# A change to a kernel

A Trainium2 kernel in raw Bass. Each change is traced through the code before it is run; then its result is given, and at the end why.

## The inputs

From the reference program:

~~~python
D_MODEL = 1024
BATCH = 1
SEQ = 256
DEPTH = 1
EPS = 1e-6
NEG = -1e30
A_HEADS = 8
A_KV_HEADS = 2
A_HEAD_DIM = 64
WINDOW = 128
BLOCK = 128
N_BUCKETS = 32
MAX_DISTANCE = 128
B_HEADS = 8
Q_LORA = 384
KV_LORA = 256
NOPE_DIM = 64
ROPE_DIM = 32
V_DIM = 64
ROPE_THETA = 10000.0
A_WIDTH = A_HEADS * A_HEAD_DIM
B_WIDTH = B_HEADS * V_DIM
MIX_WIDTH = A_WIDTH + B_WIDTH
IN_SPLITS = (A_WIDTH, A_KV_HEADS * A_HEAD_DIM, A_KV_HEADS * A_HEAD_DIM, Q_LORA, KV_LORA, ROPE_DIM)
IN_WIDTH = sum(IN_SPLITS)
N_EXPERTS = 16
EXPERT_FF = 1024
CAPACITY_FACTOR = 2
DEPTH_2 = 2
N_MIXERS = 2
S5_GROUP = 16
S5_GROUPS = D_MODEL // S5_GROUP
S5_STATE = 64
S5_CHUNK = 128
DT_MIN = 1e-3
DT_MAX = 1e-1
FOX_HEADS = 16
FOX_HEAD_DIM = D_MODEL // FOX_HEADS
Q_BLOCK = 128
FGATE_B_LO = 2.0
FGATE_B_HI = 6.0
D_FF = 2816
CONV_W = 3
N_S5 = (DEPTH_2 + 1) // 2
N_FOX = DEPTH_2 // 2
_drawn_inputs = setup_inputs
def setup_inputs(seed=0):
    out = dict(first_inputs(seed))
    for name, value in second_inputs(seed + 1).items():
        if name != "x":
            out[name + "_2"] = value
    return out
def setup_inputs(seed=0):
    import zlib
    import numpy as np
    out = dict(_drawn_inputs(seed))
    spreads = {}
    factors = {'a_sink': 8.0,
     'norm_g_2': 8.0,
     'ada_b_2': 5.599,
     's5_lam_re_2': 64.0,
     's5_lam_im_2': 64.0,
     's5_log_dt_2': 64.0,
     's5_b_re_2': 64.0,
     's5_b_im_2': 64.0,
     's5_c_re_2': 64.0,
     's5_c_im_2': 64.0,
     'ffn_conv_b_2': 8.0,
     'final_g_2': 32.78}
    for name, (base, spread) in spreads.items():
        noise = np.random.default_rng([zlib.crc32(name.encode()), seed]).standard_normal(out[name].shape)
        drawn = base * np.exp(spread * noise) if base else spread * noise
        out[name] = __import__('jax').numpy.asarray(drawn.astype(out[name].dtype))
    for name, factor in factors.items():
        out[name] = (out[name] * factor).astype(out[name].dtype)
    return out
~~~

## The kernel

This version passes the check below. Parts that the changes do not touch are left out, as marked.

~~~python
from contextlib import ExitStack
import concourse.bass as bass
import numpy as np
from concourse import mybir
F32 = mybir.dt.float32
I32 = mybir.dt.int32
F32R = mybir.dt.float32r
ALU = mybir.AluOpType
ACT = mybir.ActivationFunctionType
AX = mybir.AxisListType
ds = bass.ds
P = 128
D = 1024
T = 256
# ... lines 15 to 38 left out
SL = 4
# ... lines 40 to 59 left out
CONST = {"ident": (0, 128), "anti": (128, 128), "mask": (256, 256), "sel4": (512, 32), "sel1": (544, 1),
         "slot": (545, 128), "rope": (673, 64), "onehot": (737, LINE), "inv13": (737 + LINE, 13),
         "inv24": (750 + LINE, 24), "half2": (774 + LINE, 2), "mask2": (776 + LINE, 2), "mask8": (778 + LINE, 8),
         "mask16": (786 + LINE, 16), "sel64": (802 + LINE, 64), "all": (0, 866 + LINE)}
def constants():
# ... lines 65 to 69 left out
    part("ident")[p, p] = 1
# ... lines 71 to 74 left out
    part("slot")[:] = (p % 32)[None, :]
# ... lines 76 to 91 left out
    part("mask8")[p, p // 16] = 1
    part("mask16")[p, p % 16] = 1
    part("sel64")[p, p % 64] = 1
    part("inv24")[:] = np.float32([1 / NOPE] * 8 + [1 / ROPE] * 8 + [1 / NOPE] * 8)
    return k
def weight_plan():
    order, slot_of, nth, before, high_slot = [], {}, {}, {}, {}
    uses, holds, at = [0] * SLOTS, [None] * SLOTS, 0
    def load(name, n=1, times=1, apart=False, to=None):
        nonlocal at
        at = at if to is None else to
        first = sum(k[0] == name for k in order)
        for i in range(first, first + n):
            order.append((name, i))
            slot_of[name, i], nth[name, i], before[name, i] = at, uses[at], [holds[at]]
            holds[at] = (name, i)
            uses[at] += times
            at = (at + 1) % SLOTS
            if apart:
                high_slot[name, i] = at
                before[name, i].append(holds[at])
                holds[at] = (name, i)
                at = (at + 1) % SLOTS
    for first in (4, 2, 0):
        load("w_in", 1, apart=True, to=first)
    uses[1::2] = [1] * 3
    load("qkvb", 2, to=4)
# ... lines 119 to 127 stand in the diff
    load("ada", 2, to=2)
    load("expert", 4, NE, to=0)
    uses[slot_of["expert", SLOTS - 1]] -= 1
    load("s5", 2, apart=True, to=4)
    load("ada", 8, to=2)
    load("s5", 1, apart=True, to=4)
    load("ada", 2, to=0)
    load("s5", 1, apart=True, to=2)
    load("ada", 2, to=0)
    load("s5", 1, apart=True, to=0)
    load("s5", 1, apart=True, to=4)
    load("up0", 2, NF // 2, to=2)
    load("down0", 2, NF // 2, to=0)
    load("fox", 1, apart=True, to=4)
    load("fox", 1, apart=True, to=2)
    for first in (0, 4, 2, 0):
        load("fox", 1, apart=True, to=first)
    load("fox", 1, apart=True, to=4)
    load("fox", 1, apart=True, to=2)
    load("up1", 2, NF // 2, to=0)
    load("down1", 2, NF // 2, to=4)
    return order, slot_of, nth, before, high_slot
def released(name, i):
    if name == "w_in":
        return "z_mm", 2 * (i + 1)
    if name == "ada":
        return "ada_mm", i + 1
# ... lines 155 to 169 left out
def build(nc, x, cons, cols, rows, relb, wrt, wff, bf16z, w_in, w_qb, w_kvb, w_o, w_gate, w_up, w_down, ada_w,
          s5_in, s5_glu, s5_out, braw, craw, fox_in, fox_out, up0, dn0, up1, dn1, final_g, out):
    order, slot_of, nth_of, before, high_slot = weight_plan()
    line_dram = nc.dram_tensor("bias_line", [AH, BANK], F32).ap()
    gate_dram = nc.dram_tensor("forget_sums", [FH, T], F32).ap()
    with ExitStack() as ctx:
# ... lines 176 to 178 left out
        def S(name):
            if name not in sems:
                sems[name] = ctx.enter_context(nc.semaphore(name))
            return sems[name]
        ps = ctx.enter_context(nc.psum_tensor("ps", [P, 8, BANK], F32))
# ... lines 184 to 193 left out
        kc = sb("kc", [P, CONST["all"][1]])
# ... lines 195 to 220 left out
        def K(name, rows_=P):
            a, n = CONST[name]
            return kc[0:rows_, a:a + n]
# ... lines 224 to 233 left out
        ident = K("ident")
# ... lines 235 to 319 left out
        to = Bt_[:, 0:1024].rearrange("p (s k q j) -> p s k q j", s=2, k=2, q=4)
# ... lines 321 to 336 left out
        fg = kc[:, CONST["mask"][0]:CONST["mask"][0] + D]
# ... lines 338 to 394 left out
        filled_sem = [S(f"slot{i}_filled") for i in range(SLOTS)]
        N_PARAMS = 6
        IDENT = CONST["ident"][1]
# ... lines 398 to 405 left out
        class Chain:
            def __init__(self, eng, name):
                self.eng, self.sem, self.n, self.i, self.per, self.m = eng, S(name), 0, None, 0, 0
            def __call__(self, ins):
                ins.then_inc(self.sem, 1)
                if self.i is None:
# ... lines 412 to 416 left out
            def mark(self, ins):
                ins.then_inc(self.sem, 1)
                if self.i is None:
# ... lines 420 to 433 left out
        def _(sp):
# ... lines 435 to 442 left out
            def load(s, n, src):
                sp.dma_start(ring[:, s, 0:n], src).then_inc(filled_sem[s], 16)
# ... lines 445 to 447 left out
            def expert(e, j):
                load(slot_of["expert", j], SLOT, block(expert_src[j // 2], e * 2 + j % 2))
            def ffn_tiles(k, i, first):
                for b in range(2):
                    for name, n, src, parts in ((f"up{k}", 2048, (up0, up1)[k], ("up_low",)),
                                                (f"down{k}", 1024, (dn0, dn1)[k], ("down_low",))):
                        if first:
# ... lines 455 to 459 left out
                        load(s, n, src[ds(i * 2 + b, 1)].rearrange("a p n -> p (a n)"))
            for name, i in order:
# ... lines 462 to 467 left out
                elif name == "ada":
                    load(begin(name, i), SLOT, block(ada_w, i))
                elif name == "qkvb":
                    load(begin(name, i), (3 * 768, 2 * 1024)[i], (w_qb, w_kvb)[i])
                elif name == "w_o":
                    load(begin(name, i), SLOT, block(w_o, i))
# ... lines 474 to 482 left out
                            expert(1, j)
                        with sp.Fori(2, NE) as e:
                            for j in range(SLOTS):
                                sp.wait_ge(S("expert_mm"), e * SLOTS + (j + 1 - SLOTS))
                                expert(e, j)
                elif name == "s5":
                    load(begin(name, i), SLOT, block((s5_in, s5_glu, s5_out)[i // 2], i % 2))
                elif name == "up0" and i == 0:
                    ffn_tiles(0, 0, True)
                    with sp.Fori(1, NF // 2) as i2:
                        ffn_tiles(0, i2, False)
                elif name == "fox":
                    load(begin(name, i), SLOT, block(fox_in, i) if i < 6 else block(fox_out, i - 6))
                elif name == "up1" and i == 0:
                    ffn_tiles(1, 0, True)
                    with sp.Fori(1, NF // 2) as i2:
                        ffn_tiles(1, i2, False)
            for t in range(NT):
                sp.wait_ge(S("final"), t + 1)
                sp.dma_start(out[0, t * P:(t + 1) * P, :], XN[:, t, :]).then_inc(S("out_written"), 16)
            sp.wait_ge(S("out_written"), 16 * NT)
        @block.tensor
        def _(pe):
            def filled(name, i, more=0):
                s = slot_of[name, i]
                pe.wait_ge(filled_sem[s], filled_at(name, i, more))
# ... lines 509 to 514 stand in the diff
                    pe.wait_ge(S("xn_first1"), max(1, k))
                for c in range(NC):
                    if c == NC // 2:
                        pe.wait_ge(S("xn_normed"), k + 1)
                        if k != 1:
                            pe.wait_ge(S("xn_normed1"), max(1, k))
                    for t in range(NT):
                        last = pe.transpose(ps[:, c // 2, (c % 2) * T + t * P:(c % 2) * T + t * P + P],
                                            XN[:, t, c * P:c * P + P], ident)
                    if c % 2:
                        last.then_inc(S("xn_turned"), 1)
            def ht_ready(k):
                pe.wait_ge(S("ht_act"), k + 1)
                pe.wait_ge(S("ht_dve"), k + 1)
            def first_ready(k):
                pe.wait_ge(S("ht_act"), k + 1)
                pe.wait_ge(S("ht_low0"), SPLIT_TURNS.index(k) + 1)
            def second_ready(k):
                pe.wait_ge(S("ht_dve"), k + 1)
            def ada_product(n):
                m = n % STEPS
                w = filled("ada", n).rearrange("p (c n) -> p c n", c=NC)
                if n == 0:
                    pe.wait_ge(S("silu_c"), 1)
                elif m == 0:
                    pe.wait_ge(S("ada_copied"), n // STEPS)
                    pe.wait_ge(S("ada_kept"), n // STEPS)
                for c in range(NC):
                    j = c % 4
                    last = mm(ps[32 * j:32 * j + 32, 7, :], silz[:, c, STEPS - 1 - m:STEPS + 31 - m], w[:, c, :],
                              m == 0 and c < 4, m == STEPS - 1 and c >= 4, tile_position=(0, 32 * j))
                last.then_inc(S("ada_mm"), 1)
            def ada_turn(layer):
                pe.wait_ge(S("ada_copied"), layer + 1)
                for k in range(4):
                    last = mm(ps[:, 7, STEPS * k:STEPS * k + STEPS], adaS[:, layer % 2, k * P:k * P + P],
# ... lines 551 to 561 left out
            def rows_by_parts(name, i, lh, ll, banks, sem, turned=None, by_pairs=None):
                wh, wl = parts(name, i)
                quarters = [(t, c) for c in (0, 4) for t in range(NT)] if turned is not None else [(0, 0), (0, 4),
                                                                                                   (1, 0), (1, 4)]
                for n, (t, c0) in enumerate(quarters):
                    if c0 and not any(c for _, c in quarters[:n]):
                        part_ready(name, i, 1)
                        if turned is not None:
                            second_ready(turned)
                    for c in range(c0, c0 + 4):
                        if by_pairs and t == 0 and c % 2 == 0:
                            pe.wait_ge(S(by_pairs), c // 2 + 1)
                        for j, (l, w) in enumerate(((lh, wh), (ll, wh), (lh, wl))):
                            last = mm(ps[:, banks[t], :], l[:, c, t * P:t * P + P], w[:, c, :], c + j == 0,
# ... lines 576 to 578 left out
            def features(name, i, rh, rl, banks, sem, second_half=None, turned=None):
                wh, wl = parts(name, i)
                for n, (f, c0) in enumerate(((0, 0), (2, 0), (0, 4), (2, 4), (1, 0), (1, 4), (3, 0), (3, 4))):
                    if n == 2:
# ... lines 583 to 585 left out
                        if turned is not None:
                            second_ready(turned)
                    for c in range(c0, c0 + 4):
                        for j, (w, h) in enumerate(((wh, rh), (wl, rh), (wh, rl))):
                            last = mm(ps[:, banks[f // 2], (f % 2) * T:(f % 2) * T + T],
# ... lines 591 to 593 left out
            def gate_rows(layer, banks):
                for c in range(NC):
                    last = mm(ps[:, banks[c // 4], (c % 4) * P:(c % 4) * P + P],
                              mod[:, layer, 16 + c:17 + c].to_broadcast([P, P]), ident, True, True)
# ... lines 598 to 601 left out
            for n, (_, w) in enumerate(Z_COLS):
                wh, wl = (ringr[:, x_, 0:NC * w].rearrange("p (c n) -> p c n", c=NC)
                          for x_ in (high_slot["w_in", n], slot_of["w_in", n]))
                for t in range(NT):
                    for c in range(NC):
# ... lines 607 to 610 left out
                        for j, (l, w_) in enumerate(((XNr, wh), (hl, wh), (XNr, wl))):
                            last = mm(ps[:, 2 * n + t, 0:w], l[:, c, t * P:t * P + P], w_[:, c, 0:w], c + j == 0,
                                      c == 7 and j == 2)
                    last.then_inc(S("z_mm"), 1)
                if n == 0:
                    pe.wait_ge(S("params"), 16 * N_PARAMS)
                    mm(ps[0:AH, 6, 0:LINE], rb[:, :], K("onehot", BUCKETS + 1), True, True
                       ).then_inc(S("line_mm"), 1)
            ada_product(0)
# ... lines 620 to 622 left out
            for t in range(NT):
                for h in range(AH):
                    last = pe.transpose(ps[0:AD, 2 * t + h // 4, (h % 4) * P:(h % 4) * P + P],
                                        z[:, t, h * AD:h * AD + AD], ident)
                    if h % 4 == 3:
                        last.then_inc(S("qa_turned"), 1)
            for t in range(NT):
                for g in range(AKV):
                    last = pe.transpose(ps[0:AD, 4, (2 * t + g) * P:(2 * t + g) * P + P],
                                        z[:, t, Z_K + g * AD:Z_K + g * AD + AD], ident)
            last.then_inc(S("qa_turned"), 1)
            pe.wait_ge(S("zc_normed"), 1)
            for j in range(5):
                if j == 4:
                    pe.wait_ge(S("qa_copied"), 1)
                    pe.wait_ge(S("qk_split"), 1)
                for t in range(NT):
                    o = (j % 2) * T + t * P
                    last = pe.transpose(ps[:, (5, 6, 0)[j // 2], o:o + P], z[:, t, Z_CQ + j * P:Z_CQ + j * P + P],
                                        ident)
                if j in (1, 3, 4):
                    last.then_inc(S("c_turned"), 1)
            ada_product(1)
            pe.wait_ge(S("c_copied"), 5)
            pe.wait_ge(S("qa_copied"), 4)
            pe.wait_ge(S("qk_split"), 4)
            wq = filled("qkvb", 0)[:, 0:3 * 768].rearrange("p (c n) -> p c n", c=3)
            for t in range(NT):
                for n in range(2):
                    for c in range(3):
                        last = mm(ps[:, 2 * t + n, 0:384], cT[:, c, t * P:t * P + P],
                                  wq[:, c, 384 * n:384 * n + 384], c == 0, c == 2)
                    last.then_inc(S("qkv_mm"), 1)
            wk = filled("qkvb", 1)[:, 0:2 * 1024].rearrange("p (c n) -> p c n", c=2)
            pe.wait_ge(S("qk_split"), 5)
            for t in range(NT):
                for n in range(2):
                    if t == 1 and n == 1:
                        pe.wait_ge(S("qkv_copied"), 1)
                    for c in range(2):
                        last = mm(ps[:, (4, 5, 6, 0)[2 * t + n], :], cT[:, 3 + c, t * P:t * P + P],
                                  wk[:, c, BANK * n:BANK * n + BANK], c == 0, c == 1)
# ... lines 665 to 670 stand in the diff
                if g == 4:
                    ada_product(3)
                    ada_product(4)
                    pe.wait_ge(S("kb_normed"), 1)
                if g == 7:
                    pe.wait_ge(S("qb_copied"), 1)
                t = g // 2 % 2
                for h in range(4 * (g % 2), 4 * (g % 2) + 4):
                    src = qb[:, t, h * BQ:h * BQ + BQ] if g < 4 else kB[:, t, h, :]
                    last = pe.transpose(ps[0:BQ, g % 7, (h % 4) * P:(h % 4) * P + P], src, ident)
                last.then_inc(S("qb_turned" if g < 4 else "kb_turned"), 1)
            def scores(s):
                u, t, half, n = half_unit(s)
                for h in range(4 * (s % 2), 4 * (s % 2) + 4):
                    o = score(h, n)
                    if u < 2:
                        mm(o, qTa[:, h, t * P:t * P + P], kTa[:, h // 4, :], True, False)
                        mm(o, qTa[0:AD, h, t * P:t * P + P], kTl[0:AD, h // 4, :], False, False)
                        for L in (Lh, Ll):
                            last = mm(o, antiR, L[:, h, P * (1 - t):P * (1 - t) + T], False, L is Ll)
                    elif u < 4:
                        last = mm(o, qTb[0:BQ, h, t * P:t * P + P], kTb[0:BQ, h, :], True, True)
                    else:
                        f, r = (8 * half + h) // 2, h % 2
                        last = mm(o, fqT[64 * r:64 * r + 64, f, t * P:t * P + P],
                                  fkT[64 * r:64 * r + 64, f, 0:n], True, True)
                last.then_inc(S("scores_mm"), 1)
            def turn_probs(g):
# ... lines 699 to 702 left out
                for h in range(2):
                    for kb in range(n // P):
                        o = (2 * h + kb) * P
                        last = pe.transpose(ps[:, 4 + g % 2, o:o + P],
                                            Pex[:, 2 * (g % 4) + h, kb * P:kb * P + P], ident)
                last.then_inc(S("pt_turned"), 1)
            def outputs(g):
                u, t, half, n = half_unit(g // 2)
                pe.wait_ge(S("pt_copied"), g + 1)
                if g % 4 == 0 and u:
                    pe.wait_ge(S("o_copied"), u)
                pt = PT if u < 4 else PT2
                for hh in range(2):
                    h = 2 * (g % 4) + hh
                    for kb in range(n // P):
                        if u < 2:
                            v = z[:, kb, Z_V + AD * (h // 4):Z_V + AD * (h // 4) + AD]
                        elif u < 4:
                            v = kv[:, kb, P * h + NOPE:P * h + P]
                        else:
                            a = 512 * half + 64 * h
                            v = fv[:, kb, a:a + 64]
                        o = (2 * hh + kb) * P
                        last = mm(ps[:, 6, 64 * h:64 * h + 64], pt[:, g % 2, o:o + P], v, kb == 0,
                                  kb == n // P - 1)
                last.then_inc(S("pv_mm"), 1)
# ... lines 729 to 734 stand in the diff
                    if s < first + 6:
                        scores(s + 2)
                    between(s)
# ... lines 738 to 749 stand in the diff
            ada_product(7)
            first_ready(1)
            for i in range(2):
                rows_by_parts("w_o", i, XNr, wol, ((4, 5), (6, 0))[i], "wo_mm", turned=None if i else 1)
# ... lines 754 to 759 stand in the diff
                    last = mm(ps[:, 4, t * NE:t * NE + NE], HT[:, c, t * P:t * P + P], wr[:, c, :], c == 0, c == 7)
            last.then_inc(S("logits_mm"), 1)
            ada_product(10)
            pe.wait_ge(S("aff_ready"), 1)
            for t in range(NT):
                last = pe.transpose(ps[0:NE, 5, t * P:t * P + P], aff[:, t, :], ident)
# ... lines 766 to 776 stand in the diff
            def gather(half):
                for c in range(NC):
                    for t in range(NT):
                        for part in (xgh, xgl):
                            last = mm(ps[:, 4 + c // 2, (c % 2) * T:(c % 2) * T + T],
                                      part[:, t * D + c * P:t * D + c * P + P], GallR[:, t, half * T:half * T + T],
                                      t == 0 and part is xgh, t == 1 and part is xgl)
                    last.then_inc(S("xe_mm"), 1)
            gather(0)
            def expert(i, b):
                def at(per, add):
                    return i * (2 * per) + (b * per + add)
                zero = type(i) is int and i + b == 0
                def grouped(j, lhs, bank, first):
                    if j < SLOTS - 1:
                        w = filled("expert", j, i * 2 + b)
                    elif zero:
                        pe.wait_ge(S("extra_filled"), 16)
                        w = E_[:, :]
                    else:
                        w = filled("expert", j, i * 2 + (b - 1))
                    w = w.rearrange("p (c n) -> p c n", c=4)
                    for n in range(2):
                        for c in range(4):
                            last = mm(ps[32 * c:32 * c + 32, bank + n, :], lhs[:, c, :],
                                      w[:, c, BANK * n:BANK * n + BANK], first, not first,
                                      tile_position=(0, 32 * c))
                    last.then_inc(S("expert_mm"), 1)
                if type(i) is not int:
# ... lines 806 to 811 stand in the diff
                    grouped(j, rows[:, 4 * (j % 2):4 * (j % 2) + 4, :], 2 * (j // 2), j % 2 == 0)
                if type(i) is int and b:
                    pe.wait_ge(S("xe_copied"), 2 * NC)
                pe.wait_ge(S("gw_ready"), at(1, 1))
                for t in range(NT):
                    last = pe.transpose(ps[:, 7, t * P:t * P + P], Gw[:, t, :], ident)
                last.then_inc(S("sct_mm"), 1)
                for s_, (src, sem) in enumerate(((Gs, "g_copied"), (Us, "u_copied"))):
                    pe.wait_ge(S(sem), at(1, 1))
                    for f in range(NC):
# ... lines 822 to 827 stand in the diff
                pe.wait_ge(S("sct_copied"), at(1, 1))
                if b:
                    pe.wait_ge(S("table_ready"), i + 1)
                    for k in range(2):
                        for n in range(SL):
                            o = (k * SL + n) * S5P
                            last = mm(ps[:, 7, o:o + S5P], Bx[:, k, n, :], K("sel64"), True, True)
                    for q in range(4):
                        for k in range(2):
                            last = mm(ps[32 * q:32 * q + 32, 4, 0:SL * S5C], Bx[:, k, 0, 32 * q:32 * q + 32],
                                      OW[:, q, k, 0:SL, :].rearrange("p n c -> p (n c)"), k == 0, k == 1,
                                      tile_position=(0, 32 * q))
                    last.then_inc(S("table_mm"), 1)
                pe.wait_ge(S("y0_copied"), at(1, 1))
                pe.wait_ge(S("y1_copied"), at(1, 1))
                for n in range(2):
                    for t in range(NT):
                        mm(ps[:, 2 * n + t, :], ScT[:, t * P:t * P + P], Ys[:, BANK * n:BANK * n + BANK],
                           True, True).then_inc(S("scatter_mm"), 1)
                if b:
                    pe.wait_ge(S("bt_copied"), i + 1)
                    pe.wait_ge(S("kc_copied"), i + 1)
            expert(0, 0)
            gather(1)
            expert(0, 1)
# ... lines 853 to 859 stand in the diff
            pe.wait_ge(S("u_copied5"), 4)
            def bu(ct):
                pe.wait_ge(S("st_ready"), 2 * ct + 1)
                if ct:
                    pe.wait_ge(S("rot_in"), ct)
                for k in range(2):
                    for n in range(SL):
                        for q in range(4):
                            r = slice(32 * q, 32 * q + 32)
                            last = mm(ps[:, q, k * TJ:k * TJ + TJ], Bst[r, ct % 2, k, n, :],
                                      uP[r, ct, SL - 1 - n, :], n == 0, n == SL - 1, tile_position=(32 * q, 0))
                last.then_inc(S("bu_mm"), 1)
            def near(ct):
                pe.wait_ge(S("near_ready"), 2 * ct + 2)
                if ct >= 2:
                    pe.wait_ge(S("y_copied"), ct - 1)
                for n in range(SL):
                    w = (SL - n) * TJ
                    mm(ps[:, 4 + ct % 2, n * TJ:T], Kx[:, ct % 2, n, :], uT[:, ct, 0:w], n == 0, False)
            def far(ct):
                pe.wait_ge(S("st_ready"), 2 * ct + 2)
                pe.wait_ge(S("rot_out"), ct + 1)
                for n in range(SL):
                    for k in range(2):
                        for q in range(4):
                            last = mm(ps[32 * q:32 * q + 32, 4 + ct % 2, n * TJ:n * TJ + TJ],
                                      Cst[:, ct % 2, q, k * SL + n, :], xst[:, ct % 2, q, k, 0:TJ], False, k == 1,
                                      tile_position=(0, 32 * q))
                last.then_inc(S("cy_mm"), 1)
            def ada_step(k):
                if k and k % STEPS == 0:
                    ada_turn((ADA_FIRST + k) // STEPS - 1)
                if k < ADA_STEPS - ADA_FIRST:
                    ada_product(ADA_FIRST + k)
            bu(0)
            for ct in range(NC):
                near(ct)
                for k in ADA_AT[ct][0]:
                    ada_step(k)
                if ct + 1 < NC:
                    bu(ct + 1)
                for k in ADA_AT[ct][1]:
                    ada_step(k)
                if ct == NC - 1:
                    pe.wait_ge(S("mod_ready"), 1)
                    pe.wait_ge(S("ada_kept"), LAYERS)
                    gate_rows(0, (6, 7))
                far(ct)
            pe.wait_ge(S("y_low"), 1)
            for i in range(2):
                features("s5", 2 + i, XNr, yl, (2 * i, 2 * i + 1), "glu_mm", None if i else "y_low")
            pe.wait_ge(S("gate_copied"), 1)
            for i in range(2):
# ... lines 913 to 919 stand in the diff
                    pe.wait_ge(S("up_low"), i * 2 + (NF * k + b + 1))
                    for a in range(2):
                        for c in range(NC):
                            if first and a == 0 and c == NC // 2:
                                second_ready(turned)
                            for j, (w, h) in enumerate(((uh, HTh), (ul, HTh), (uh, HTl))):
                                last = mm(ps[:, b, a * T:a * T + T], w[:, b, a, c * P:c * P + P], h[:, c, :],
                                          c + j == 0, c == NC - 1 and j == 2)
                    last.then_inc(S("up_mm"), 1)
                def down(i, b, closing=False):
                    pe.wait_ge(S("down_low"), i * 2 + (NF * k + b + 1))
                    pe.wait_ge(S("g_ready"), i * 2 + (NF * k + b + 1))
                    for n in range(2):
                        for t in range(NT):
                            for g, w in ((gh, dh), (gl, dh), (gh, dl)):
                                last = mm(ps[:, 4 + 2 * n + t, :], g[:, b, t * P:t * P + P],
                                          w[:, b, BANK * n:BANK * n + BANK], False, False)
                            if closing and n + t < 2:
                                closed(4 + 2 * n + t)
                    last.then_inc(S("down_mm"), 1)
                    if closing:
                        closed(7)
                def closed(b):
                    mm(ps[:, b, :], zb[0:1, 0:P], zb[0:1, :], False, True).then_inc(S("ffn_mm"), 1)
                first_ready(turned)
                up(0, 0, True)
                gate_rows(2 * k + 1, (2, 3))
                with pe.Fori(0, NF // 2 - 1) as i:
                    up(i, 1)
                    down(i, 0)
                    up(i + 1, 0)
# ... lines 951 to 959 stand in the diff
            for i in range(2):
                features("fox", 2 + i, XNr, foxl, (4 + 2 * i, 5 + 2 * i), "fox_mm")
            pe.wait_ge(S("fk_copied"), 1)
            for c in range(NC):
                last = mm(ps[0:FH, 4, 0:T], wf[:, c, :], HT[:, c, :], c == 0, c == NC - 1)
            last.then_inc(S("f_mm"), 1)
            pe.wait_ge(S("fq_copied"), 4)
            rows_by_parts("fox", 4, XNr, foxl, (0, 1), "fox_mm")
            pe.wait_ge(S("F_parts"), 2)
            pe.wait_ge(S("fk_copied"), 4)
            for t in range(NT):
                last = pe.transpose(ps[:, 5, t * FH:t * FH + FH], ft[0:FH, 0, t * P:t * P + P],
                                    K("ident")[0:FH, 0:FH])
            last.then_inc(S("f_mm"), 1)
            gate_rows(2, (6, 7))
            rows_by_parts("fox", 5, XNr, foxl, (2, 3), "fox_mm")
            pe.wait_ge(S("fv_copied"), 4)
            pe.wait_ge(S("gate_copied"), 3)
            def turn_heads(r):
                pe.wait_ge(S("o_copied"), 5 + r)
                if r == 1:
                    pe.wait_ge(S("o_high"), 1)
                for c in range(4):
                    last = pe.transpose(ps[:, O_BANKS[r], c * P:c * P + P],
                                        XN[:, r // 2, (4 * (r % 2) + c) * P:(4 * (r % 2) + c) * P + P], ident)
                last.then_inc(S("o_turned"), 1)
            def project(n, t, bank, r):
                pe.wait_ge(S("w_low"), 2 * (12 + n) + 2)
                pe.wait_ge(S("o_low"), 2 * t + r + 1)
                wh, wl = (ringr[:, s, :].rearrange("p (c n) -> p c n", c=NC)
                          for s in (high_slot["fox", 6 + n], slot_of["fox", 6 + n]))
                for c in range(4 * r, 4 * r + 4):
                    for j, (l, w) in enumerate(((oh, wh), (foxl, wh), (oh, wl))):
                        last = mm(ps[:, bank, :], l[:, c, t * P:t * P + P], w[:, c, :], c + j == 0,
                                  c == NC - 1 and j == 2)
# ... lines 995 to 1000 stand in the diff
                    pe.wait_ge(S("o_high"), 2)
                if s >= 14:
                    project(0, 0, 7, s - 14)
                if s == 15:
                    turn_heads(2)
            attention(8, out_between)
            project(1, 0, 2, 0)
            turn_heads(3)
            project(1, 0, 2, 1)
            for r in range(2):
                for n in range(2):
                    project(n, 1, 4 + n, r)
            ffn(1, 6)
        @block.scalar
        def _(act):
            own = Chain(act, "act_own")
            act.dma_start(kc[:, 0:IDENT], cons[:, 0:IDENT]).then_inc(S("ident_loaded"), 16)
            act.dma_start(pc[:, :], cols).then_inc(S("cols_loaded"), 16)
            act.dma_start(kc[:, IDENT:], cons[:, IDENT:]).then_inc(S("params"), 16)
            act.dma_start(pr[:, :], rows.partition_broadcast(P)).then_inc(S("params"), 16)
            act.dma_start(rb[:, :], relb).then_inc(S("params"), 16)
            act.dma_start(wr[:, :, :], wrt).then_inc(S("params"), 16)
            act.dma_start(wf[:, :, :], wff).then_inc(S("params"), 16)
            act.dma_start(zb[:, :], bf16z).then_inc(S("params"), 16)
            def root(k, before, value, scaled=True):
                own(act.activation(warm[:, :], ident[:, 0:1], ACT.Sqrt))
# ... lines 1027 to 1050 left out
            def ada_copy(layer):
                act.wait_ge(S("ada_mm"), STEPS * (layer + 1))
                act.activation(adaS[:, layer % 2, :], ps[:, 7, :], ACT.Copy).then_inc(S("ada_copied"), 1)
            def ada_keep(layer):
                act.wait_ge(S("ada_turned"), layer + 1)
                act.activation(modraw[:, layer, :].rearrange("p (m k) -> p k m", k=4),
                               ps[:, 7, 0:4 * STEPS].rearrange("p (k m) -> p k m", k=4), ACT.Copy
                               ).then_inc(S("ada_kept"), 1)
# ... lines 1059 to 1109 left out
                act.activation(cT[:, j, :], ps[:, (5, 6, 0)[j // 2], (j % 2) * T:(j % 2) * T + T], ACT.Copy,
                               scale=C("cq", j) if j < 3 else C("ckv", j - 3)).then_inc(S("c_copied"), 1)
            for g in range(8):
                if g == 6:
                    act.wait_ge(S("qkv_var"), 1)
                    act.activation(rs24[:, :, 0:16], ss24[:, :, 0:16], ACT.Sqrt).then_inc(S("qkv_std"), 1)
                act.wait_ge(S("qkv_mm"), g + 1)
                t, n = g // 2 % 2, g % 2
                if g < 4:
                    act.activation(qb[:, t, 384 * n:384 * n + 384], ps[:, g, 0:384],
                                   ACT.Copy).then_inc(S("qkv_copied"), 1)
                else:
                    act.activation(kv[:, t, BANK * n:BANK * n + BANK], ps[:, (4, 5, 6, 0)[g - 4], :],
                                   ACT.Copy).then_inc(S("qkv_copied"), 1)
            act.wait_ge(S("line_spread"), 16)
            act.activation(Lh[:, :, :], Lb[:, :, :], ACT.Copy)
            act.activation(antiR, K("anti"), ACT.Copy)
            act.wait_ge(S("qkv_var"), 2)
            act.activation(rs24[:, :, 16:24], ss24[:, :, 16:24], ACT.Sqrt).then_inc(S("qkv_std"), 1)
            for g in range(4):
                act.wait_ge(S("qb_turned"), g + 1)
                t, h = g // 2, 4 * (g % 2)
                act.activation(qTb[0:BQ, h:h + 4, t * P:t * P + P],
                               ps[0:BQ, g, :].rearrange("p (h t) -> p h t", h=4), ACT.Copy,
                               scale=C("qbg")[0:BQ]).then_inc(S("qb_copied"), 1)
            act.wait_ge(S("qkv_mm"), 8)
            for s in range(8):
# ... lines 1137 to 1145 stand in the diff
            act.activation(rs13[:, 0, 0:4], ss13[:, 0, 0:4], ACT.Sqrt).then_inc(S("qkv_std"), 1)
            act.dma_start(craw_[:, :], craw).then_inc(S("c_loaded"), 16)
            features_in(1, lambda c: C("outg", c), None, (XNr, wol))
            act.wait_ge(S("s5_mul"), 1)
            act.activation(tk[:, 5, :], tk[:, 3, :], ACT.Sin).then_inc(S("s5a"), 1)
            act.activation(tk[:, 6, :], tk[:, 4, :], ACT.Sin).then_inc(S("s5a"), 1)
            root(1, "x_added", 4)
            features_in(2, lambda c: C("ln2", c), None)
            act.wait_ge(S("xn_turned"), 12)
            act.activation(xgh, XNf, ACT.Copy).then_inc(S("rows_high"), 1)
            act.wait_ge(S("logit_max"), 1)
            for t in range(NT):
                last = act.activation(lg[:, t, :], ps[:, 4, t * NE:t * NE + NE], ACT.Exp, bias=rmx[:, 1, t:t + 1],
                                      accum_out=rmx[:, 2, t:t + 1])
                last.then_inc(S("logit_exp"), 1)
            ada_copy(1)
            ada_keep(1)
            act.wait_ge(S("ada_kept"), ADA_FIRST // STEPS)
            act.dma_start(adaS[:, :, :].rearrange("p k n -> p (k n)"), braw).then_inc(S("b_loaded"), 16)
            def gathered(half):
                for c in range(NC):
                    act.wait_ge(S("xe_mm"), half * NC + (c | 1) + 1)
                    act.activation(xeA[:, c, half * T:half * T + T], ps[:, 4 + c // 2, (c % 2) * T:(c % 2) * T + T],
                                   ACT.Copy, scale=C("ln2", c)).then_inc(S("xe_copied"), 1)
            gathered(0)
            def expert(i, b):
                def at(per, add):
                    return i * (2 * per) + (b * per + add)
                if type(i) is not int:
# ... lines 1175 to 1254 left out
            act.activation(GBs.rearrange("p (b n) -> p b n", b=2), ps[:, 6:8, :], ACT.Copy
                           ).then_inc(S("gate_copied"), 1)
# ... lines 1257 to 1261 left out
            def ffn(k, turned, layer, roots):
                def up_high(i, b, first=False):
                    name = f"up{k}"
                    act.wait_ge(filled_sem[slot_of[name, b]], filled_at(name, b, i))
                    if not first:
# ... lines 1267 to 1269 left out
                def down_high(i, b, first=False):
                    name = f"down{k}"
                    act.wait_ge(filled_sem[slot_of[name, b]], filled_at(name, b, i))
                    if not first:
# ... lines 1274 to 1283 left out
                act.activation(GB.rearrange("p (b n) -> p b n", b=2), ps[:, 2:4, :], ACT.Copy
                               ).then_inc(S("gate_copied"), 1)
                def tiles(i, ups, first=False, ahead=None):
                    for b in range(2):
# ... lines 1288 to 1293 left out
                        if b == 0:
                            down_high(i, 1, first)
                            if ahead is not None:
# ... lines 1297 to 1324 left out
            for j in range(4):
# ... lines 1326 to 1329 left out
                if j == 1:
                    act.wait_ge(S("gate_mm"), 3)
                    act.activation(GBx.rearrange("p (b n) -> p b n", b=2), ps[:, 6:8, :], ACT.Copy
                                   ).then_inc(S("gate_copied"), 1)
                    apart_high(act, 13)
                    own(act.activation(warm[:, :], ident[:, 0:1], ACT.Exp))
# ... lines 1336 to 1462 left out
        def _(v):
# ... lines 1464 to 1478 left out
            def features_in(k, scale, bias, split=None, amid=None):
                for c in range(4, 8):
                    v.wait_ge(S("xn_turned"), 4 * k + c // 2 + 1)
                    src = ps[:, c // 2, (c % 2) * T:(c % 2) * T + T]
                    if scale is None:
                        last = v.tensor_copy(HT[:, c, :], src)
                    elif bias is None:
# ... lines 1486 to 1668 left out
            def attention(first, between):
                maxima(first)
                maxima(first + 1)
                for s in range(first, first + 8):
                    probs_copied(2 * s)
                    probs_copied(2 * s + 1)
                    if s < first + 6:
# ... lines 1676 to 1780 left out
            for _r in range(CAP // 8):
# ... lines 1782 to 1789 left out
            for t in range(NT):
                last = tt(GallR[:, t, :].rearrange("p (e s) -> p e s", s=CAP),
                          K("slot")[:, 0:CAP].unsqueeze(1).to_broadcast([P, NE, CAP]),
                          bcast(posT[:, t, :], [P, NE, CAP]), ALU.is_equal)
            last.then_inc(S("gall_ready"), 1)
            def modulation(kept, a, b):
                v.wait_ge(S("ada_kept"), kept)
# ... lines 1797 to 1802 left out
            def expert(i, b):
                def at(per, add):
                    return i * (2 * per) + (b * per + add)
                for t in range(NT):
                    last = ts(Gw[:, t, :], K("slot"), posT[:, t, ds(i * 2 + b, 1)], aff[:, t, ds(i * 2 + b, 1)],
# ... lines 1808 to 1815 left out
                if b:
                    v.wait_ge(S("table_mm"), i + 1)
                    kc = Kc_[:, ds(i * (SL * S5C), SL * S5C)]
                    stt(kc[:, 0:S5C], K("mask16"), pc[:, ds(i + COLS["s5d"][0], 1)], ps[:, 4, 0:S5C], ALU.mult,
                        ALU.add)
                    v.tensor_copy(kc[:, S5C:SL * S5C], ps[:, 4, S5C:SL * S5C]).then_inc(S("kc_copied"), 1)
# ... lines 1822 to 1866 left out
            for ct in range(NC):
# ... lines 1868 to 1876 left out
                for s, turn in enumerate(turns(ct)):
                    last = tt(to[:, s], g, turn, ALU.mult)
# ... lines 1879 to 1881 left out
                tt(xst[:, b, :, 0, 1:TJ + 1], to[:, 0, 0], to[:, 1, 1], ALU.subtract)
                tt(xst[:, b, :, 1, 1:TJ + 1], to[:, 0, 1], to[:, 1, 0], ALU.add).then_inc(S("rot_out"), 1)
# ... lines 1884 to 1906 left out
            v.wait_ge(S("gate_copied"), 1)
            add_gated(GBs, (4, 5, 6, 7), "s5out_mm", 0)
            def ffn(k, turned, layer, roots):
# ... lines 1910 to 1926 left out
                def tiles(i, ups, ahead=None):
                    for b in range(2):
# ... lines 1929 to 1943 left out
                        if b == 0:
                            down_low(i, 1)
                            if ahead is not None:
# ... lines 1947 to 1955 left out
                v.wait_ge(S("gate_copied"), layer + 1)
# ... lines 1957 to 2004 left out
            v.wait_ge(S("gate_copied"), 3)
# ... lines 2006 to 2073 left out
~~~

## The check

Each version is built for the chip and then run in the instruction-level simulator with its race detector on. The run must end, and the outputs must be finite and agree with the reference within bounds. A version can fail by a data race, a semaphore race, a deadlock, NaN or inf, wrong values, a read of memory that it has not written, or a refusal by the build. The simulator fills memory that was never written with NaN and refuses most reads of bytes that still belong to an earlier tile.

## Change 1, to the kernel above

~~~diff
--- before.py
+++ after.py
@@ -119,9 +119,10 @@
     load("ada", 2, to=2)
     load("ada", 2, to=0)
     load("ada", 1, to=2)
+    load("ada", 1, to=3)
     load("w_o", 1, apart=True, to=4)
     load("w_o", 1, apart=True, to=0)
-    for slot in (3, 2, 3, 2, 3):
+    for slot in (2, 3, 2, 3):
         load("ada", 1, to=slot)
     order.append(("extra", 0))
     load("expert", 2, NE, to=4)
@@ -509,6 +510,9 @@
                 return ring[:, s, :]
             def mm(o, l, r, a, z_, **kw):
                 return pe.matmul(o, l, r, start=a, stop=z_, skip_group_check=True, **kw)
+            def keep_busy(n, bank):
+                for _r in range(n):
+                    mm(ps[:, bank, 0:T], ident, kc[:, 0:T], True, True)
             def turn(k):
                 pe.wait_ge(S("xn_first"), k + 1)
                 if k != 1:
@@ -665,6 +669,7 @@
                     last.then_inc(S("qkv_mm"), 1)
             ada_product(2)
             pe.wait_ge(S("qkv_copied"), 8)
+            keep_busy(2, 6)
             for g in range(8):
                 if g == 0:
                     pe.wait_ge(S("qb_rotated"), 2)
@@ -729,6 +734,8 @@
             def attention(first, between):
                 scores(first)
                 scores(first + 1)
+                if first == 8:
+                    keep_busy(8, 7)
                 for s in range(first, first + 8):
                     turn_probs(2 * s)
                     turn_probs(2 * s + 1)
@@ -738,12 +745,18 @@
                     outputs(2 * s)
                     outputs(2 * s + 1)
             pe.wait_ge(S("qb_copied"), 4)
+            ada_product(5)
+            keep_busy(3, 1)
             pe.wait_ge(S("kb_copied"), 4)
             def ada_between(s):
-                if s == 2:
-                    ada_product(5)
-                if s == 4:
+                if s == 1:
+                    pe.wait_ge(S("ada_copied"), 1)
+                    keep_busy(2, 7)
                     ada_turn(0)
+                if s == 3:
+                    pe.wait_ge(S("ada_kept"), 1)
+                if s in (3, 4, 6, 7):
+                    keep_busy(2, 7)
             attention(0, ada_between)
             ada_product(6)
             turn(1)
@@ -754,6 +767,7 @@
             for n in (8, 9):
                 ada_product(n)
             turn(2)
+            keep_busy(2, 6)
             ht_ready(2)
             for t in range(NT):
                 for c in range(NC):
@@ -766,11 +780,13 @@
             last.then_inc(S("logits_mm"), 1)
             ada_product(11)
             ada_turn(1)
+            keep_busy(2, 3)
             pe.wait_ge(S("pos_ready"), 1)
             for t in range(NT):
                 last = pe.transpose(ps[:, 6, t * NE:t * NE + NE], aft[0:NE, 5, t * P:t * P + P],
                                     K("ident")[0:NE, 0:NE])
             last.then_inc(S("logits_mm"), 1)
+            keep_busy(3, 3)
             pe.wait_ge(S("gall_ready"), 1)
             pe.wait_ge(S("rows_low"), 1)
             pe.wait_ge(S("ada_kept"), ADA_FIRST // STEPS)
@@ -806,6 +822,8 @@
                     pe.wait_ge(S("xe_ready"), i * 2 + (b - 1))
                 pe.wait_ge(S("x_added"), at(4, 4))
                 for j in range(4):
+                    if j == 3 and type(i) is not int:
+                        keep_busy(5, 5)
                     if zero and j < 2:
                         pe.wait_ge(S("xe_copied"), 4 * j + 4)
                     rows = xeA[:, :, b * CAP:b * CAP + CAP] if type(i) is int else xe
@@ -822,6 +840,7 @@
                         last = mm(ps[:, 4, s_ * T + f * CAP:s_ * T + f * CAP + CAP], src[:, f * P:f * P + P],
                                   K("sel4"), True, True)
                 last.then_inc(S("sum_mm"), 1)
+                keep_busy(2, 6)
                 pe.wait_ge(S("act_ready"), at(1, 1))
                 for j in range(4, 6):
                     grouped(j, aT[:, 4 * (j % 2):4 * (j % 2) + 4, :], 5, j == 4)
@@ -853,7 +872,9 @@
             with pe.Fori(1, NE // 2) as i:
                 for b in range(2):
                     expert(i, b)
+            keep_busy(8, 5)
             turn(3)
+            keep_busy(4, 5)
             first_ready(3)
             for i in range(2):
                 features("s5", i, XNr, s5l, (4 + 2 * i, 5 + 2 * i), "u_mm", turned=None if i else 3)
@@ -913,7 +934,9 @@
                 rows_by_parts("s5", 4 + i, y2h, y2l, (4 + 2 * i, 5 + 2 * i), "s5out_mm",
                               by_pairs=None if i else "y2_ready")
             def ffn(k, turned):
+                keep_busy(8, 0)
                 turn(turned)
+                keep_busy(5, 4)
                 for b in range(4, 8):
                     mm(ps[:, b, :], zb[0:1, 0:P], zb[0:1, :], True, False)
                 def up(i, b, first=False):
@@ -951,9 +974,13 @@
                     down(i, 1)
                 up(NF // 2 - 1, 1)
                 down(NF // 2 - 1, 0)
+                pe.wait_ge(S("gate_copied"), 2 * k + 2)
+                keep_busy(7, 3)
                 down(NF // 2 - 1, 1, True)
             ffn(0, 4)
+            keep_busy(8, 3)
             turn(5)
+            keep_busy(4, 4)
             first_ready(5)
             for i in range(2):
                 features("fox", i, XNr, foxl, (2 * i, 2 * i + 1), "fox_mm", turned=None if i else 5)
@@ -995,6 +1022,8 @@
                 if r:
                     last.then_inc(S("foxout_mm"), 1)
             def out_between(s):
+                if s < 10:
+                    keep_busy(2, 7)
                 if s in (10, 12):
                     turn_heads(s // 2 - 5)
                 if s == 14:
@@ -1137,9 +1166,9 @@
                 exponentials(s)
                 if s < 4:
                     wo_high(s // 2, s % 2)
-                if s == 3:
+                if s == 0:
                     ada_copy(0)
-                if s == 5:
+                if s == 2:
                     ada_keep(0)
             own(act.activation(warm[:, :], ident[:, 0:1], ACT.Sqrt))
             act.wait_ge(S("qkv_var"), 3)
~~~

### Trace

1. Hunks in order.
- Plan: `("ada", 5)` is loaded before `w_o`, still into slot 3.
- PE: new `keep_busy(n, bank)`, writing columns 0:256 of a bank from `ident` and `kc[:, 0:T]`.
- After `qkv_copied` 8: bank 6.
- `attention(8)`: bank 7, 8 times.
- `ada_product(5)` moves before attention 0, then bank 1; `ada_between` is retimed, with fills in bank 7.
- After `turn(2)`: bank 6. Around the turns after `pos_ready`: bank 3, twice.
- Expert: bank 5 before `j == 3` in the loop, bank 6 after `sum_mm`.
- After the expert loop and `turn(3)`: bank 5.
- `ffn`: bank 0, bank 4, then a `gate_copied` wait and bank 3.
- After `ffn(0, 4)`: bank 3, then bank 4 after `turn(5)`.
- `out_between`: bank 7 for s < 10.
- ACT: `ada_copy(0)` moves from s 3 to 0, `ada_keep(0)` from 5 to 2.

2. Slot plan. Before: ada 0..4 in slots 2, 3, 0, 1, 2; w_o 0 in 4 and 5; w_o 1 in 0 and 1; ada 5..9 in 3, 2, 3, 2, 3. After: ada 5 in slot 3, then w_o, then ada 6..9 in 2, 3, 2, 3. Slots and `nth` are equal; slot 3's previous holder is still ada 1, released at `ada_mm` 2. `ada_product(1)` runs before the qkv products, so SP is not held. w_o 1 needs ada 2 and 3, whose products are at the latest inside the g == 4 branch. No load waits on a later product.

3. Operands of `keep_busy`. K = 128, M = 128, N = 256 fp32, 1 KiB inside a 2 KiB bank: legal. Columns 0:128 come from `ident_loaded`; columns 128:256 from the second kc DMA, counted in `params`. PE waits `S("params"), 16 * N_PARAMS` at n == 0, before the first call. `fg` begins at column 256 and does not overlap. The DVE name `kc = Kc_[...]` is local to another function. Is columns 128:256 rewritten anywhere? ACT issues `act.activation(antiR, K("anti"), ACT.Copy)` after its eight qkv copies, and only `line_spread` stands between. If `antiR` were an in-place view of `anti`, that write would be unordered with the first `keep_busy`, which starts at `qkv_copied` 8. The definition of `antiR` is left out, so this stays open; the printed lines show a source and a destination under different names.

4. Bank 6 after `qkv_copied` 8. Its last product is kv group 6, read by ACT as `(4, 5, 6, 0)[g - 4]`. Count 8 covers it. Bank 0 was already reused for group 7 on `qkv_copied` 1 alone, which fits ACT being the evacuator. The next user is the g == 6 transpose, on PE itself.

5. Bank 1 before attention. Last content is the g == 1 transpose, read by ACT with `qb_copied`; PE has waited for 4. Groups 4..7 use banks 4, 5, 6, 0, so the missing `kb_copied` does not matter there. Closed.

6. Ada group in bank 7. Products 0..5 accumulate; a `start=True` matmul in between would clear their bits over the bank, as the Trainium skill's PSUM page states. The fill in between goes to bank 6; the bank 1 fill follows product 5. Product 5 brings `ada_mm` to 6. ACT at s 0 waits 6 and copies; PE at s 1 waits `ada_copied` 1, fills bank 7 and turns into columns 0:24. ACT at s 2 waits `ada_turned` 1 and reads; PE at s 3 waits `ada_kept` 1 before the next fill, and s 4, 6, 7 follow. `ada_product(6)` starts with `m == 0` and overwrites. No fill meets unread data.

7. Can those waits form a cycle? PE at s 1 has issued scores up to 3; ACT's `ada_copy` needs only exponentials(0), `wo_high(0, 0)` and `ada_mm` 6, all upstream. PE already needs exponentials(1) for turn_probs(2). ACT at s 2 needs scores(2), issued at PE s 0, and the turn at PE s 1. PE at s 3 already needs exponentials(3), which follow `ada_keep(0)`. No cycle. Whether `adaS` or `modraw` shares bytes with something live between s 0 and s 3 is in left-out lines.

8. Bank 6 after `turn(2)`: w_o output for t = 0, i = 1. `turn(2)` waits `xn_first` 3, `xn_normed` 3 and `xn_normed1` 2; a row norm consumes every product of the row, so the bank has been read. Products 6..9 are open in bank 7, untouched. Bank 3 later holds turn(2) chunks 6 and 7, covered by `ht_ready(2)`; experts start bank 3 afresh at j == 2.

9. Experts. Loop trip i = 1, b = 0: bank 5 was last read under `y0_copied`, and expert(0, 1) waited for both y copies before its scatter. The open group in banks 2 and 3 at j == 3 is in other banks. Bank 6 in expert(0, 0) held gather(0); `xe_copied` 8 was waited at j == 1. In expert(0, 1), 16 was waited before the Gw turn. In trip 1 with b = 1, the previous expert waited for its y copies; the table products use banks 7 and 4. The last trip, i = 7, is the same, and the fills into bank 5 after the loop follow its y waits.

10. `ffn(0, 4)`: bank 0 held the first glu pair; the s5 output product waits `y2_ready` up to 4, which needs that pair. Bank 4 comes after `turn(4)`, where the bank-4 zeroing matmul already stood. `ffn(1, 6)`: bank 0 held scores or turned heads; later probabilities and `o_low` 4, waited by project(…, 1), consume them. Near the end, `gate_copied` is 1 for s5, 2 for ffn 0, 3 for fox, 4 for ffn 1, matching `2 * k + 2`. Bank 3 held the gate rows and is used by neither up (0, 1) nor down (4..7). ACT copies the gate before its tiles, so the wait is reachable.

11. After ffn 0, bank 3 is free by that wait; bank 4 after `turn(5)` was consumed by the gated add before the norm. Fox attention: bank 7 held fq features (`fq_copied` 4 waited) and gate rows (`gate_copied` 3 waited). Fills at s 8 and 9 precede turn_heads at 10 and the bank 7 projection at 14.

12. Weighing. Every bank fill has a wait covering its last printed reader, and the ada reordering is acyclic. The riskiest new access is the read of `kc[:, 128:256]` beside ACT's `antiR` write; only the separate name speaks for it. For the banks, the riskiest is bank 7 at s 3, closed by `pe.wait_ge(S("ada_kept"), 1)`. The forecast is a pass, with a data race as the remaining doubt.

Verdict before the run: it passes the check (chance of passing: 72 in 100).

### Result

The version passed the check. It also gave the right result on a Trainium2 chip.

## Why change 1 passed

A near version failed with a data race:

~~~text
PsumBankConflict: PSUM bank conflict (core 0): PE WRITE(ps) and the earlier Activation READ(ps) both use PSUM bank 5, partitions 0-31, and nothing orders them: the earlier instruction is Activation instruction #142 and engine PE is only synchronized with Activation instructions through #138.
Prior Instruction I-4738 : ACT Activation wait:S[xe_mm]>=12 out=[dt.float32@XH_set+1792:[[4096, 128], [1, 256]]] in=[dt.float32@ps_set+2816:[[4096, 128], [1, 256]], 0, dt.float32@pc_set+11:[[450, 128], [1, 1]], 0] func=ActivationFunctionType.Copy  update:S[xe_copied]++1
[cut]
~~~

From that version to this one:

~~~diff
--- before.py
+++ after.py
@@ -823,5 +823,5 @@
                 pe.wait_ge(S("x_added"), at(4, 4))
                 for j in range(4):
-                    if j == 3:
+                    if j == 3 and type(i) is not int:
                         keep_busy(5, 5)
                     if zero and j < 2:
~~~

The easiest place to break is bank 5 before `j == 3` in `expert`. `if j == 3 and type(i) is not int:` keeps the fill out of `expert(0, 0)` and `expert(0, 1)`.

In `expert(0, 1)`, PE has just issued `gather(1)` into banks 4 to 7. ACT drains it in `gathered(1)`. PE first waits for that drain with `pe.wait_ge(S("xe_copied"), 2 * NC)`, which stands after the `j` loop. A fill at `j == 3` comes before it.

The near version had only `if j == 3:`. Its message names the pair's banks and the ACT copy: `S[xe_mm]>=12`, source `ps_set+2816` (5 × 512 + 256, bank 5), destination `XH_set+1792` (3 × 512 + 256). That is chunk 3 of half 1. PE issues the `expert(0, 0)` fill before `gather(1)` and the `Fori` fills after the `xe_copied` 16 wait, so the colliding fill is the one in `expert(0, 1)`.

In the `Fori` trips both gathers are drained. Bank 5 then holds the previous expert's products, whose copies PE waited for with `y0_copied` and `y1_copied`.

The deciding rule is the message's, on one bank and one set of partitions. The Trainium skill's PSUM page likewise says two engines on one bank and quadrant collide on the chip. This version also gave the right result on a chip; the near version on a chip is not run.

The trace in hindsight. The forecast was right. Step 9 decided the expert fills: it tied bank 5 in the loop to the y copies, and placed the `xe_copied` 16 wait before the Gw turn, both correct. It did not ask why `expert(0, 1)` skips the bank 5 fill at `j == 3`, though that wait comes after the `j` loop; step 12 put the greatest bank risk at bank 7, s 3. Step 11 has one false detail: bank 7 held the fk features, not fq. The `fq_copied` 4 wait stands before banks 0 and 1 are rewritten, and `pe.wait_ge(S("fk_copied"), 4)` stands before `gate_rows(2, (6, 7))`. Its conclusion holds, because PE waits for both, and for `gate_copied` 3, before the fills.

The result settles step 3's doubt about `antiR` for this build, and step 7's about `adaS` and `modraw`. Those doubts, the bodies of `exponentials` and `turn_probs`, and the users of bank 0 before `ffn(1, 6)` in step 10 rested on left-out lines.

To carry over. When filler matmuls are added to a helper that is called both unrolled and inside a loop, check for each call whether the wait that drains the target PSUM bank stands before or after the filler.
